# A change to a kernel

A Trainium2 kernel in raw Bass. Each change is traced through the code before it is run; then its result is given, and at the end why.

## The inputs

From the reference program:

~~~python
D_MODEL = 1024
BATCH = 1
SEQ = 2048
DEPTH = 1
CHUNK = 64
EPS = 1e-6
GLA_HEADS = 4
GLA_DK = D_MODEL // 2 // GLA_HEADS
GLA_DV = D_MODEL // GLA_HEADS
GLA_RANK = 16
GLA_TAU = 16.0
SWA_HD = 64
SWA_HEADS = D_MODEL // SWA_HD
SWA_KV_HEADS = max(SWA_HEADS // 8, 1)
WINDOW = 128
WINDOW_CHUNKS = max(WINDOW // CHUNK, 1)
ROPE_THETA = 10000.0
GLA_QK = GLA_HEADS * GLA_DK
GLA_V = GLA_HEADS * GLA_DV
SWA_Q = SWA_HEADS * SWA_HD
SWA_KV = SWA_KV_HEADS * SWA_HD
SPLITS = (GLA_QK, GLA_QK, GLA_V, GLA_RANK, GLA_V, SWA_Q, SWA_KV, SWA_KV, SWA_Q, D_MODEL, D_MODEL)
D_IN = GLA_QK + GLA_QK + GLA_V + GLA_RANK + GLA_V + SWA_Q + SWA_KV + SWA_KV + SWA_Q + D_MODEL + D_MODEL
kernel_name = "hybrid_gla_swa_sink_gated_merge"
_drawn_inputs = setup_inputs
def setup_inputs(seed: int = 0) -> dict:
    key = jax.random.key(seed)
    ks = jax.random.split(key, 16)
    f32 = jnp.float32
    x = jax.random.normal(ks[0], (BATCH, SEQ, D_MODEL), f32)
    offset = jax.random.randint(ks[1], (BATCH, 1), 0, 4096, dtype=jnp.int32)
    positions = (offset + jnp.arange(SEQ, dtype=jnp.int32)[None, :]).astype(jnp.int32)
    g_pre = 1.0 + 0.02 * jax.random.normal(ks[2], (DEPTH, D_MODEL), f32)
    w_in = jax.random.normal(ks[3], (DEPTH, D_MODEL, D_IN), f32) * D_MODEL ** -0.5
    w_decay_up = jax.random.normal(ks[4], (DEPTH, GLA_RANK, GLA_QK), f32) * GLA_RANK ** -0.5
    b_decay_up = 0.1 * jax.random.normal(ks[5], (DEPTH, GLA_QK), f32)
    g_gla = 1.0 + 0.02 * jax.random.normal(ks[6], (DEPTH, GLA_HEADS, GLA_DV), f32)
    attn_sinks = 0.5 * jax.random.normal(ks[7], (DEPTH, SWA_HEADS), f32)
    w_branch_gla = jax.random.normal(ks[8], (DEPTH, GLA_V, D_MODEL), f32) * GLA_V ** -0.5
    w_branch_swa = jax.random.normal(ks[9], (DEPTH, SWA_Q, D_MODEL), f32) * SWA_Q ** -0.5
    b_merge = 0.02 * jax.random.normal(ks[10], (DEPTH, 2 * D_MODEL), f32)
    w_out = jax.random.normal(ks[11], (DEPTH, D_MODEL, D_MODEL), f32) * D_MODEL ** -0.5
    g_post = 1.0 + 0.02 * jax.random.normal(ks[12], (DEPTH, D_MODEL), f32)
    return {"x": x, "positions": positions, "g_pre": g_pre, "w_in": w_in,
            "w_decay_up": w_decay_up, "b_decay_up": b_decay_up, "g_gla": g_gla,
            "attn_sinks": attn_sinks, "w_branch_gla": w_branch_gla, "w_branch_swa": w_branch_swa,
            "b_merge": b_merge, "w_out": w_out, "g_post": g_post}
def setup_inputs(seed=0):
    import zlib
    import numpy as np
    out = dict(_drawn_inputs(seed))
    spreads = {}
    factors = {'g_gla': 3.944, 'attn_sinks': 8.0, 'b_merge': 8.0, 'g_post': 4.081}
    for name, (base, spread) in spreads.items():
        noise = np.random.default_rng([zlib.crc32(name.encode()), seed]).standard_normal(out[name].shape)
        drawn = base * np.exp(spread * noise) if base else spread * noise
        out[name] = __import__('jax').numpy.asarray(drawn.astype(out[name].dtype))
    for name, factor in factors.items():
        out[name] = (out[name] * factor).astype(out[name].dtype)
    return out
~~~

## The kernel

This version passes the check below. Parts that the changes do not touch are left out, as marked.

~~~python
import numpy as np
import concourse.bass as bass
from concourse import mybir
from contextlib import ExitStack
from collections import namedtuple
P = 128
D = 1024
SEQ = 2048
SB = 1024
NSB = SEQ // SB
HT = SB // 2
NT = SB // P
KH = 4
HEADS_A, DK, DV = 4, 128, 256
CH = 64
HD = 64
RANK = 16
TAU = 16.0
EPS = 1e-6
# ... lines 20 to 22 left out
ORDER = ([("v", 0), ("qk", 0), ("v", 1)]
# ... lines 24 to 28 left out
NGS = len(ORDER)
NH = 29
PLAIN = 3
Group = namedtuple("Group", "n sb kind idx fast at size")
GROUPS = []
# ... lines 34 to 39 left out
NS = GROUPS[-1].at + GROUPS[-1].size
SLOT = [(g, i) for g in GROUPS for i in range(g.size)]
BASE = [GROUPS[sb * NGS].at for sb in range(NSB)]
# ... lines 43 to 61 left out
QUARTER = {"B11": 0, "B12": 1, "B21": 2, "B22": 3}
# ... lines 63 to 66 left out
    for _j, _name in enumerate(FAST_ORDER if _g.fast else PLAIN_ORDER if _g.n else FIRST_ORDER):
# ... lines 68 to 78 left out
for _sb in range(NSB):
    _h = H_SLOT[_sb]
    GA_SLOT.append(dict(A11=_h["A11"], A12=_h["S2"], A21=_h["S1"], A22=_h["S3"]))
    GB_SLOT.append(dict(A11=_h["A12"], A12=_h["A22"], A21=_h["S4"], A22=_h["A11"]))
    Y_SLOT.append(dict(A11=_h["S2"], A12=_h["S1"], A21=_h["S3"], A22=7))
    H_SLOT.append(dict(A11=_h["A22"], S2=_h["S4"], S1=_h["A11"], S3=_h["S2"], A12=_h["S1"], A22=_h["S3"],
                       S4=_h["A12"]))
QUARTERS = ("A11", "A12", "A21", "A22")
Fill = namedtuple("Fill", "n sb what name place load split free")
FILLS = []
def fill(sb, what, name, place, load, split, free):
    FILLS.append(Fill(len(FILLS), sb, what, name, place, load, split, free))
for _name in ("A11", "A12", "A21", "A22", "S1", "S2", "S4", "S3"):
    fill(0, "h", _name, H_SLOT[0][_name], -1, dict(S1=8, S2=12, S4=15, S3=8 * PLAIN - 1).get(_name, -1),
# ... lines 93 to 100 stand in the diff
        fill(_sb, "gb", _name, GB_SLOT[_sb][_name], _e + _load, _e + _split, _e + _free)
    if _sb + 1 < NSB:
        for _name, _load, _split, _free in (("A11", 60, 64, 59), ("S2", 61, 66, 62), ("S1", 68, 70, 63),
                                            ("S4", 70, 74, 58), ("S3", 76, 92, 90), ("A12", 78, 95, 91),
                                            ("A22", 96, 98, 94)):
            fill(_sb + 1, "h", _name, H_SLOT[_sb + 1][_name], _e + _load, _e + _split, _e + _free)
FILL_NO = {(f.sb, f.what, f.name): f.n for f in FILLS}
NHEAD = 8
# ... lines 109 to 111 left out
BLOB = 18
LR = (28, 29)
DECAY = {31 + 15 * t // 4: t for t in range(NT)}
KV = [GROUPS[sb * NGS + ORDER.index(("kvB", 0))].at for sb in range(NSB)]
# ... lines 116 to 122 stand in the diff
RB_JOB = 6
HPREP = {104 + 20 * j: j for j in range(KH)}
# ... lines 125 to 135 stand in the diff
        unit = 2.0 ** (np.floor(np.log2(abs(rest))) - 6)
        part = float(np.round(rest / unit) * unit)
        parts.append(part)
        rest -= part
    return parts + [float(np.float32(rest))]
COLS = dict(gpre=8, ggla=8, bmerge=16, gpost=8, inv_freq=1, half_pi=1, one=1, ind=2, ones=2, sinks=16)
# ... lines 142 to 157 left out
def build(nc, x, xq, w, wd, wlr, pos, cols, mats, out):
# ... lines 159 to 180 left out
    with ExitStack() as ctx:
# ... lines 182 to 199 left out
        tmp = [tile(f"tmp{n}", [P, HT], f32, tmp_at[n]) for n in range(2)]
# ... lines 201 to 239 left out
        ga = tile("ga", [P, 4, P], f32, m + 19 * K1)
# ... lines 241 to 246 left out
        acc = [tile(f"acc{n}", [P, HT], f32, m + 16 * K1 + 2 * K1 * n) for n in range(2)]
        tab = tile("tab", [P, 2, SB], f32, stage_at)
        v_tm = tile("v_tm", [P, 4, P], f32, stage_at + 16 * K1)
        rb = tile("rb", [P, 2, HT], f32, stage_at)
        x_tok = [tile(f"x_tok{n}", [P, D], f32, stage_at + 4 * K1 + 4 * K1 * n) for n in range(2)]
        hx = [tile(f"hx{n}", [P, HT], f32, stage_at + 4 * K1 + 2 * K1 * n) for n in range(7)]
# ... lines 253 to 256 left out
        keep = [tile(f"keep{n}", [P, 8, HT], f32, a_at[end[q]]) for n, q in enumerate(("A11", "A22"))]
        x_end = [tile("x_end0", [P, 8, HT], f32, a_at[end["S4"]]), tile("x_end1", [P, 8, HT], f32, stage_at)]
# ... lines 259 to 265 left out
        r_sm = tile("r_sm", [P, 10, NT], f32)
# ... lines 267 to 272 left out
        cs, c0 = {}, 0
# ... lines 274 to 277 left out
        pu = [ctx.enter_context(nc.psum_tensor(f"pu{b}", [P, HT], f32)) for b in range(3)]
        pm = [ctx.enter_context(nc.psum_tensor(f"pm{b}", [P, HT], f32)) for b in range(5)]
        def sem(name):
            return ctx.enter_context(nc.semaphore(name))
        const_in, pos_in, prep_in, tab_in, blob_in = (sem(n) for n in ("const_in", "pos_in", "prep_in", "tab_in",
                                                                       "blob_in"))
        xs_in = [sem(f"xs_in{q}") for q in range(4)]
        x_head_in = [sem(f"x_head_in{t}") for t in range(NT)]
        first_in = [sem(f"first_in{n}") for n in range(2)]
        raw_in = [sem(f"raw_in{n}") for n in range(2)]
        fill_ok = [sem(f"fill_in_ok{n}") for n in range(2)]
        ct_out = [sem(f"ct_out{n}") for n in range(4)]
        blob_out, tab_out, pad_out, vtm_out, gb_out, ga_out, h_out = (
            sem(n) for n in ("blob_out", "tab_out", "pad_out", "vtm_out", "gb_out", "ga_out", "h_out"))
        dw_out = [sem(f"dw_out{n}") for n in range(2)]
        swa_in = [sem(f"swa_in{n}") for n in range(2)]
        swa_v_in = [sem(f"swa_v_in{n}") for n in range(2)]
        swa_z_in = sem("swa_z_in")
        gla_in = [sem(f"gla_in{n}") for n in range(2)]
        gla_z_in = sem("gla_z_in")
        gate_in = [sem(f"gate_in{n}") for n in range(2)]
        ya_in = [sem(f"ya_in{n}") for n in range(2)]
        xt_in = [sem(f"xt_in{n}") for n in range(2)]
        hx_in = sem("hx_in")
        norm_in = [sem(f"norm_in{n}") for n in range(NORM_BUFS)]
        norm_out = [sem(f"norm_out{n}") for n in range(NORM_BUFS)]
        x_end_in = [sem(f"x_end_in{n}") for n in range(2)]
        end_out = sem("end_out")
        prod_ok, lr_ok, lg_ok, sf_ok, vtr_ok, sc_ok, pt_ok, pv_ok, tr_ok, up_ok, rd_ok, ot_ok, sum_ok, rb_ok = (
            sem(n) for n in ("prod_ok", "lr_ok", "lg_ok", "sf_ok", "vtr_ok", "sc_ok", "pt_ok", "pv_ok", "tr_ok",
                             "up_ok", "rd_ok", "ot_ok", "sum_ok", "rb_ok"))
# ... lines 309 to 315 stand in the diff
        c_ok = [sem(f"c_ok{n}") for n in range(4)]
        f_ok = [sem(f"f_ok{n}") for n in range(4)]
        plain_ok = sem("plain_ok")
        u2_ok, u4_ok, t3_ok, t1_ok, t2_ok, t4_ok, a_lo_d_ok, dve_seq, prep_d_ok, trig_ok, rstd_ok = (
            sem(n) for n in ("u2_ok", "u4_ok", "t3_ok", "t1_ok", "t2_ok", "t4_ok", "a_lo_d_ok", "dve_seq",
                             "prep_d_ok", "trig_ok", "rstd_ok"))
        h_ok, s_ok, lrk_lo_ok, log_ok, la_lo_ok, ntop_ok, p_ok, pt_d_ok, gb_ok = (
            sem(n) for n in ("h_ok", "s_ok", "lrk_lo_ok", "log_ok", "la_lo_ok", "ntop_ok", "p_ok", "pt_d_ok", "gb_ok"))
        kd_ok, st_ok, o_r_ok, ga_ok, ya_ok, yb_ok, y_ok, hx_ok, n_stt_ok = (
            sem(n) for n in ("kd_ok", "st_ok", "o_r_ok", "ga_ok", "ya_ok", "yb_ok", "y_ok", "hx_ok", "n_stt_ok"))
        w_lo_ok, a_lo_p_ok, y_lo_ok, acc_ok, n_add_ok, zero_ok, ones_ok, e_add_ok = (
            sem(n) for n in ("w_lo_ok", "a_lo_p_ok", "y_lo_ok", "acc_ok", "n_add_ok", "zero_ok", "ones_ok",
                             "e_add_ok"))
        def as_f32(ap):
            return ap.bitcast(f32)
        def flat(ap):
            return ap.rearrange("p a b -> p (a b)")
# ... lines 333 to 381 left out
        HEAD_PART = dict(A11=(xs[:, 0, :, :], h_ok, 4), A12=(xs[:, 1, :, :], h_ok, 8),
                         A21=(xs[:, 2, :, :], h_ok, 12), A22=(xs[:, 3, :, :], h_ok, 16),
# ... lines 384 to 387 left out
        def _(sp):
# ... lines 389 to 392 left out
            def load_fill(f):
# ... lines 394 to 402 left out
                if f.what == "ga":
# ... lines 404 to 411 left out
                    src = ga_d
                else:
                    sp.wait_ge(gb_out, 16 * 16 * (f.sb + 1))
                    src = gb_d
# ... lines 416 to 555 left out
            for s in range(NS + 10):
# ... lines 557 to 582 left out
                if r == BLOB:
                    if sb == 0:
# ... lines 585 to 587 left out
                        sp.wait_ge(a_lo_p_ok, FILL_NO[0, "h", "S2"] + 1)
                    else:
                        sp.wait_ge(prod_ok, BASE[1])
# ... lines 591 to 597 left out
                if s == KV[sb]:
                    if sb == 0:
                        sp.wait_ge(tab_out, 32)
                    f = FILL_NO[sb, "h", "S3" if sb == 0 else "A22"]
                    sp.wait_ge(a_lo_d_ok, f + 1)
                    sp.wait_ge(a_lo_p_ok, f + 1)
                    for k in range(2):
                        for c in range(4):
                            go(tab[c * 32:(c + 1) * 32, k, :], tab_d[k, :, sb * SB:(sb + 1) * SB], tab_in)
                if s - KV[sb] in (9, 11):
                    half = 1 if s - KV[sb] == 9 else 0
                    n = 2 * sb + 1 - half
# ... lines 610 to 617 stand in the diff
                if r - 8 in SWA:
                    job = SWA[r - 8]
                    n = 16 * sb + job
                    g, t = divmod(job, NT)
# ... lines 622 to 641 left out
                if sb == 0:
# ... lines 643 to 649 left out
                        go(x_tok[t % 2][:, :], x[SB + t * P:SB + (t + 1) * P, :], xt_in[t % 2])
                    if r + 4 in HPREP:
                        j = HPREP[r + 4]
                        sp.wait_ge(x_sq_ok, NT)
# ... lines 654 to 661 stand in the diff
                            go(h_d[name][:, j, :], hx[k][:, :], h_out)
                else:
                    if r + 4 in NORM:
                        c = NORM[r + 4]
# ... lines 666 to 670 left out
                        e_, half = c // 2, c % 2
                        go(n_raw[b][:, :], raw_d[e_ * P:(e_ + 1) * P, half * HT:(half + 1) * HT], norm_in[b])
                        go(n_x[b][:, :], xq[0, 2 * half + e_ % 2, :, e_ // 2, :], norm_in[b])
                    if r - 2 in NORM:
                        c = NORM[r - 2]
                        b = c % NORM_BUFS
                        e_, half = c // 2, c % 2
                        sp.wait_ge(n_add_ok, c + 1)
                        go(out[e_ * P:(e_ + 1) * P, half * HT:(half + 1) * HT], n_raw[b][:, :], norm_out[b])
                    if e == 65:
                        sp.wait_ge(prod_ok, YBASE[1] + 64)
                        for half in range(2):
# ... lines 683 to 693 stand in the diff
            for c in ct_out:
                sp.wait_ge(c, 16 * len(STORED))
            sp.wait_ge(pad_out, 32)
            sp.wait_ge(end_out, 16 * 16)
        @block.tensor
        def _(pe):
            tr = nc.tensor.transpose
            def mm(dst, weights, moving, start=True, stop=True, again=False):
                if again:
                    return nc.tensor.matmul(dst, weights, moving, start=start, stop=stop, skip_group_check=True)
                return nc.tensor.matmul(dst, weights, moving, start=start, stop=stop)
            def fill_ready(sb, what, name):
                n = FILL_NO[sb, what, name]
                pe.wait_ge(a_lo_d_ok, n + 1)
                pe.wait_ge(a_lo_p_ok, n + 1)
# ... lines 709 to 744 left out
            def product(s):
# ... lines 746 to 766 left out
                bank = pu[bank_of(g, i)]
# ... lines 768 to 770 left out
                for j in range(KH):
                    if g.kind == "out" and g.idx == 0:
                        pe.wait_ge(y_lo_ok, 16 * g.sb + 4 * j + QUARTERS.index(name) + 1)
                    for k, (wgt, tok) in enumerate(((w_hi, a_hi), (w_hi, a_lo), (w_lo, a_hi))):
                        ins = mm(bank[:, :], wgt[n][:, j, :], tok[place][:, j, :],
                                 start=begin and j == 0 and k == 0, stop=finish and j == KH - 1 and k == 2,
                                 again=g.fast)
                ins.then_inc(prod_ok, 1)
            def first_product(g, i, name, col, begin, finish):
                f = FILL_NO[0, "h", name]
                n, place = OPERAND_NO[0, col], H_SLOT[0][name]
                bank = pu[bank_of(g, i)]
# ... lines 783 to 822 left out
            def decay_sums(n):
                pe.wait_ge(la_lo_ok, n + 1)
                pe.wait_ge(dw_ok, n)
                pe.wait_ge(vtm_ok, 2 * (n // NT + 1))
                b = n % 2
                for k, part in enumerate((la_hi, la_lo)):
                    mm(pm[4][:, :], blob[:, LATER0:NBLOB], part[b][:, :], start=k == 0, stop=k == 1)
                for h in range(HEADS_A):
                    ins = mm(pm[b][:, 2 * h:2 * h + 2], log_a[b][:, h * DK:(h + 1) * DK], cs["ind"])
                ins.then_inc(sf_ok, 1)
# ... lines 833 to 911 left out
                ins.then_inc(ot_ok, 1)
            def out_sums(sb, half, bank):
                pe.wait_ge(acc_ok, 14 * sb + 12 + 2 * half)
                for t in range(4):
# ... lines 916 to 921 stand in the diff
                             .broadcast_to([P, P]), ident[:, :])
                ins.then_inc(rb_ok, 1)
            pe.wait_ge(const_in, 32)
            for s in range(NS):
# ... lines 926 to 929 left out
                if sb and r in (SUMS, SUMS + 1):
                    out_sums(sb - 1, r - SUMS, pm[4])
                if r in LR:
# ... lines 933 to 940 stand in the diff
                    value_transposes(sb, 0)
                if r - 4 in SWA:
                    prob_transposes(16 * sb + SWA[r - 4])
# ... lines 944 to 958 left out
                    out_transposes(16 * sb + GLA[r - 6])
                if s == NS - 2:
                    out_sums(NSB - 1, 0, pm[0])
# ... lines 962 to 969 stand in the diff
        def _(act):
            A = nc.scalar.activation
            seq = {"n": 0}
            def link(ins):
                seq["n"] += 1
                ins.then_inc(act_seq, 1)
                act.wait_ge(act_seq, seq["n"])
            def split_w(o):
                if o.name in QUARTER:
                    raw_there(act, o.g, QUARTER[o.name])
                    src = w_raw[o.g.n % 2][:, QUARTER[o.name], :]
                else:
                    done, src = {"T3": (t3_ok, t3), "T1": (t1_ok, t1), "T2": (t2_ok, t2), "T4": (t4_ok, t2)}[o.name]
                    act.wait_ge(done, fast_no(o.g) + 1)
                    src = src[:, :]
                if o.n >= NWB:
                    act.wait_ge(prod_ok, OPERANDS[o.n - NWB].end + 1)
                A(flat(w_hi[o.n % NWB][:, :, :]), src, ACT.Copy).then_inc(w_hi_ok, 1)
            def split_fill(f):
                if f.n >= NHEAD:
                    k = (f.n - NHEAD) % 2
                    act.wait_ge(fill_ok[k], 16 * ((f.n - NHEAD) // 2 + 1))
                    src = fill_in[k]
                else:
                    src, done, value = HEAD_PART[f.name]
# ... lines 995 to 1021 left out
            for s in range(NS + 10):
# ... lines 1023 to 1025 left out
                if s == PREP:
                    act.wait_ge(prep_in, 48)
                    A(wd_hi[:, :], wd_raw[:, :], ACT.Copy).then_inc(prep_a_ok, 1)
                    act.wait_ge(prep_d_ok, 1)
                    A(lr_w[:, :, 0:RANK], lr_raw[:, :, :], ACT.Copy).then_inc(prep_a_ok, 1)
                    A(later_f[:, :], later_raw[:, :], ACT.Copy).then_inc(prep_a_ok, 1)
                if s == TRIG_END:
                    act.wait_ge(trig_ok, TRIG)
                    A(tmp[1][:, :], tmp[0][:, :], ACT.Sin).then_inc(sin_ok, 1)
                    A(r_abs[:, :], r_abs[:, :], ACT.Sin, scale=-1.0, bias=cs["half_pi"]).then_inc(sin_ok, 1)
                if r in LR:
                    half = LR.index(r)
                    act.wait_ge(lr_ok, 2 * sb + half + 1)
                    if sb:
                        act.wait_ge(y_ok, 16 * sb)
                    A(lrk[0:96, half * HT:(half + 1) * HT], pm[half][0:96, :], ACT.Copy).then_inc(lrk_hi_ok, 1)
                if s == KV[sb] + 3:
                    act.wait_ge(tab_in, 16 * 8 * (sb + 1))
# ... lines 1044 to 1051 stand in the diff
                    A(log_a[n % 2][:, :], pm[4][:, :], ACT.Exp, scale=1.0 / TAU).then_inc(dw_ok, 1)
                if r - 2 in DECAY:
                    n = NT * sb + DECAY[r - 2]
                    act.wait_ge(log_ok, n + 1)
                    act.wait_ge(sf_ok, max(n - 1, 0))
                    A(la_hi[n % 2][:, :], log_a[n % 2][:, :], ACT.Copy).then_inc(la_hi_ok, 1)
                if r in DECAY:
                    n = NT * sb + DECAY[r]
# ... lines 1060 to 1064 left out
                    A(t_[:, :], t_[:, :], ACT.Ln, bias=cs["one"]).then_inc(soft_ok, 1)
                if s - KV[sb] in (7, 9):
# ... lines 1067 to 1070 left out
                    A(flat(v_tm[:, :, :]), pm[4][:, :], ACT.Copy, scale=0.25).then_inc(vtm_ok, 1)
                if r - 4 in SWA:
# ... lines 1073 to 1075 left out
                    A(flat(prob_t[:, 0:4, :]), pm[2][:, :], ACT.Copy).then_inc(pt_a_ok, 1)
# ... lines 1077 to 1116 left out
                if g and g.fast:
# ... lines 1118 to 1125 left out
                    if g.kind in ("zA", "zB"):
                        for tile_n, lag in ((3, 3), (0, 4), (2, 5), (1, 6)):
                            if i == lag:
# ... lines 1129 to 1138 left out
                                src = ct[tile_n] if tile_n else pu[0]
                                A(tmp[1 if tile_n < 2 else 0][:, :], src[:, :], ACT.Tanh,
                                  scale=0.5).then_inc(tanh_ok, 1)
                    elif g.kind in ("mA", "mB"):
                        e0 = 2 * g.idx + (8 if g.kind == "mB" else 0)
                        for tile_n, lag in ((3, 3), (0, 4), (2, 5), (1, 6)):
                            if i == lag:
# ... lines 1146 to 1150 left out
                                else:
                                    act.wait_ge(prod_ok, s + 1)
                                    ct_free(act, g, 0)
                                    A(ct[0][:, :], pu[0][:, :], ACT.Tanh, scale=0.5, bias=bias).then_inc(c_ok[0], 1)
                    elif i == 4:
# ... lines 1156 to 1159 left out
                        A(ct[0][:, :], pu[0][:, :], ACT.Copy).then_inc(c_ok[0], 1)
                elif g and ((g.n and i % 2) or (not g.n and i % 4 > 1)):
                    c = i // 2 if g.n else 2 * (i // 4) + i % 2
                    bank = pu[bank_of(g, i)]
                    if g.n < PLAIN:
                        act.wait_ge(prod_ok, s + 1)
                        ct_free(act, g, c)
                        A(ct[c][:, :], bank[:, :], ACT.Copy).then_inc(plain_ok, 1)
                    elif g.kind == "out":
                        act.wait_ge(prod_ok, s + 1)
                        half, e = c // 2, 2 * g.idx + c % 2
                        if e == 0:
                            act.wait_ge(y_ok, 16 * (g.sb + 1))
                            A(acc[half][:, :], bank[:, :], ACT.Square)
                        else:
# ... lines 1175 to 1181 stand in the diff
                            ct_free(act, g, c)
                            dst = ct[c][:, :]
                        A(dst, bank[:, :], ACT.Copy).then_inc(out_ok, 1)
                for c in range(4):
                    g = step(s, 2 * c + 2)
                    if g and g.kind == "yB":
                        number = 16 * g.sb + 4 * g.idx + c
                        act.wait_ge(y_ok, number + 1)
                        place = Y_SLOT[g.sb][QUARTERS[c]]
                        A(a_hi[place][:, g.idx, :], ct[c][:, :], ACT.Copy).then_inc(y_hi_ok, 1)
# ... lines 1192 to 1194 left out
        def _(dve):
            V = nc.vector
            TT, TS, STT = V.tensor_tensor, V.tensor_scalar, V.scalar_tensor_tensor
            seq = {"n": 0}
            prep = {"n": 0}
            def link(ins):
                seq["n"] += 1
                ins.then_inc(dve_seq, 1)
                dve.wait_ge(dve_seq, seq["n"])
# ... lines 1204 to 1215 left out
            def rstd(mean, t, y, done):
                link(TS(t.bitcast(i32), mean.bitcast(i32), 1, None, ALU.arith_shift_right))
                link(TS(y.bitcast(i32), t.bitcast(i32), -1, 0x5F3759DF, ALU.mult, ALU.add))
                for k in range(NEWTON):
                    link(STT(t, y, -0.5, mean, ALU.mult, ALU.mult))
                    link(TT(t, t, y, ALU.mult))
                    ins = STT(y, t, 1.5, y, ALU.add, ALU.mult)
                    if k == NEWTON - 1:
                        ins.then_inc(done, 1)
                    else:
                        link(ins)
            def split_fill(f):
                dve.wait_ge(a_hi_ok, 2 * f.n + 1)
                src = fill_in[(f.n - NHEAD) % 2] if f.n >= NHEAD else HEAD_PART[f.name][0]
# ... lines 1230 to 1235 stand in the diff
            def head_rstd(half):
                c = slice(4 * half, 4 * half + 4)
                bank = pm[2 * half]
                dve.wait_ge(sq_head_ok, 4 * half + 4)
                link(TS(bank[:, 0:4], r_sm[:, 8, c], 1.0 / D, EPS, ALU.mult, ALU.add))
                rstd(bank[:, 0:4], bank[:, 4:8], r_sm[:, 5, c], rstd_ok)
            def head_quarter(q):
# ... lines 1243 to 1245 left out
                for j in range(KH):
                    k = 2 * j + o
                    STT(xs[:, q, j, :], xs[:, q, j, :], cs["gpre"][:, k:k + 1], pm[2 * half + 1][:, :],
                        ALU.mult, ALU.mult).then_inc(h_ok, 1)
            def head_sum(name):
# ... lines 1251 to 1257 left out
                for f in fills:
                    dve.wait_ge(a_lo_d_ok, FILL_NO[0, "h", f] + 1)
                    dve.wait_ge(a_lo_p_ok, FILL_NO[0, "h", f] + 1)
                for part in range(2):
                    js = slice(2 * part, 2 * part + 2)
                    TT(flat(dst[:, js, :]), flat(a[:, js, :]), flat(b[:, js, :]), op).then_inc(s_ok, 1)
            def turn(g, half, o):
# ... lines 1265 to 1267 left out
                dve.wait_ge(cos_ok, 2 * (g.sb + 1))
# ... lines 1269 to 1277 left out
                TT(tmp[o][rows, :], x_[rows, :], tab[rows, 1, half * HT:(half + 1) * HT], ALU.mult)
                link(TT(x_[rows, :], x_[rows, :], pm[2 + half][rows, :], ALU.mult))
            def turned(g, half):
                x1, x2 = ct[2 * half], ct[2 * half + 1]
# ... lines 1282 to 1287 stand in the diff
            link(TS(nsink[:, :], cs["sinks"], -1.0, None, ALU.mult))
            head_rstd(0)
            head_quarter(0)
            split_fill(FILLS[0])
# ... lines 1292 to 1298 left out
            for s in range(NS + 10):
# ... lines 1300 to 1423 left out
                if r - 6 in GLA:
                    n = 16 * sb + GLA[r - 6]
                    pr = n % 16 // NT
# ... lines 1427 to 1430 left out
                    for e in range(4):
                        ins = STT(ga[:, e, :], pm[1][:, e * P:(e + 1) * P], gate_g[:, 4 * pr + e:4 * pr + e + 1],
                                  z_g[:, e, :], ALU.mult, ALU.mult)
                    ins.then_inc(ga_ok, 1)
# ... lines 1435 to 1454 stand in the diff
                    c = NORM[r]
                    b = c % NORM_BUFS
                    dve.wait_ge(norm_in[b], 32 * (c // NORM_BUFS + 1))
                    dve.wait_ge(rb_sb_ok, 4)
                    STT(n_raw[b][:, :], n_raw[b][:, :], cs["gpost"][:, c // 2:c // 2 + 1], rb[:, c % 2, :],
                        ALU.mult, ALU.mult).then_inc(n_stt_ok, 1)
                g, i = at(s)
                z = g is not None and g.kind in ("zA", "zB")
                if g and g.fast:
                    n = fast_no(g)
                    early = g.n % NGS == group_no(0, "kvB", 0) + 1
                    if i == 1:
                        dve.wait_ge(prod_ok, s + 1)
                        dve.wait_ge(p1_ok, n + 1)
                        TT(u2[:, :], u2[:, :], pu[1][:, :], ALU.add).then_inc(u2_ok, 1)
                    elif i == 2:
# ... lines 1471 to 1475 left out
                        TT(ct[3][:, :], u2[:, :], pu[2][:, :], ALU.add).then_inc(u4_ok, 1)
                    elif i == 3:
                        dve.wait_ge(prod_ok, s + 1)
                        dve.wait_ge(u4_ok, n + 1)
                        TT(ct[3][:, :], ct[3][:, :], pu[1][:, :], ALU.add).then_inc(c_ok[3], 1)
# ... lines 1481 to 1490 left out
                elif g and i % 2:
                    c = i // 2
                    number = 16 * g.sb + 4 * g.idx + c
                    bank = pu[bank_of(g, i)]
                    if g.kind in ("yA", "yB"):
# ... lines 1496 to 1503 left out
                        else:
# ... lines 1505 to 1507 left out
                            TT(ct[c][:, :], tmp[c % 2][:, :], ya[c % 2][:, :], ALU.add).then_inc(y_ok, 1)
                for half, o, lag in ((1, 1, 4), (1, 0, 5), (1, None, 6), (0, 0, 7), (0, 1, 8), (0, None, 9)):
                    g = step(s, lag)
                    if g and g.kind in ROPED:
                        if o is None:
                            turned(g, half)
                        else:
                            if lag == 4:
                                dve.wait_ge(acc_ok, 14 * g.sb)
                            turn(g, half, o)
                for tile_n, lag in ((3, 4), (0, 5), (2, 6), (1, 7)):
                    g = step(s, lag)
                    if g and g.kind in ("zA", "zB"):
# ... lines 1521 to 1523 left out
                        if tile_n:
                            STT(ct[tile_n][:, :], t_[:, :], 1.0, ct[tile_n][:, :], ALU.add, ALU.mult) \
                                .then_inc(f_ok[tile_n], 1)
                        else:
                            ct_free(dve, g, 0)
                            STT(ct[0][:, :], t_[:, :], 1.0, pu[0][:, :], ALU.add, ALU.mult).then_inc(c_ok[0], 1)
                if s in SPLIT_AT:
                    split_fill(SPLIT_AT[s])
                if s == NS - 2 or s == NS:
                    half = 0 if s == NS - 2 else 1
                    bank = pm[2 * half]
                    c = slice(4 * half, 4 * half + 4)
# ... lines 1536 to 1541 stand in the diff
                    for e in range(8):
# ... lines 1543 to 1552 stand in the diff
            TT = G.tensor_tensor
            def split_w(o):
                pool.wait_ge(w_hi_ok, o.n + 1)
                if o.name in QUARTER:
                    src = w_raw[o.g.n % 2][:, QUARTER[o.name], :]
                else:
                    src = {"T3": t3, "T1": t1, "T2": t2, "T4": t2}[o.name][:, :]
# ... lines 1560 to 1565 stand in the diff
                TT(flat(lo[:, 2:4, :]), flat(src[:, 2:4, :]), as_f32(flat(hi[:, 2:4, :])), ALU.subtract) \
                    .then_inc(a_lo_p_ok, 1)
            G.memset(zeros[:, :], 0.0).then_inc(zero_ok, 1)
            G.memset(state[:, :, :], 0.0).then_inc(zero_ok, 1)
# ... lines 1570 to 1577 left out
            for s in range(NS + 10):
# ... lines 1579 to 1583 left out
                for ahead, name in ((7, "T3"), (6, "T1"), (5, "T2"), (2, "T4")):
                    g, i = at(s + ahead)
                    if g and g.fast and i == 0 and not col_sums_on_vector(g):
                        col_sum_waits(pool, g, name)
                        col_sum(TT, g, name)
                for c in range(4):
                    g = step(s, 2 * c + 2)
                    if g and g.kind == "yB":
                        number = 16 * g.sb + 4 * g.idx + c
                        pool.wait_ge(y_hi_ok, number + 1)
                        place = Y_SLOT[g.sb][QUARTERS[c]]
                        TT(a_lo[place][:, g.idx, :], ct[c][:, :], as_f32(a_hi[place][:, g.idx, :]), ALU.subtract) \
                            .then_inc(y_lo_ok, 1)
# ... lines 1597 to 1602 stand in the diff
                        pool.wait_ge(acc_ok, 14 * g.sb + adds)
                        TT(acc[half][:, :], acc[half][:, :], tmp[c % 2][:, :], ALU.add).then_inc(acc_ok, 1)
                if sb and r in NORM:
                    c = NORM[r]
                    b = c % NORM_BUFS
                    pool.wait_ge(n_stt_ok, c + 1)
                    TT(n_raw[b][:, :], n_raw[b][:, :], n_x[b][:, :], ALU.add).then_inc(n_add_ok, 1)
# ... lines 1610 to 1616 stand in the diff
TRIG = 20
INS = ["x", "xq", "w", "wd", "wlr", "pos", "cols", "mats"]
def kernel(x, positions, g_pre, w_in, w_decay_up, b_decay_up, g_gla, attn_sinks,
           w_branch_gla, w_branch_swa, b_merge, w_out, g_post):
# ... lines 1621 to 1623 left out
    first = dict(qA=0, kA=512, vA=1024, lr=2048, zA=2064, qB=3088, kB=4112, vB=4240, zB=4368, mA=5392, mB=6416)
    w = np.zeros((NGS, P, 4, KH, P), np.float32)
    f = np.arange(HD // 2)
    for n, (kind, j) in enumerate(ORDER):
        src = {"yA": wa, "yB": wb, "out": wo}.get(kind, w_in)
        two = np.arange(2 * P).reshape(2, P)
        if kind == "qk":
            part = np.stack([first["qA"] + j * DK + np.arange(DK), first["kA"] + j * DK + np.arange(DK)])
        elif kind == "v":
            part = first["vA"] + j * 2 * P + two
        elif kind == "qB":
            part = np.stack([np.concatenate([first["qB"] + (4 * j + h) * HD + o * (HD // 2) + f for h in range(4)])
                             for o in range(2)])
        elif kind == "kvB":
            part = np.stack([np.concatenate([first["kB"] + h * HD + o * (HD // 2) + f for h in range(2)]
                                            + [first["vB"] + o * HD + np.arange(HD)]) for o in range(2)])
        elif kind in ("zA", "zB", "mA", "mB"):
            part = first[kind] + j * 2 * P + two
        else:
            part = j * 2 * P + two
# ... lines 1644 to 1678 left out
~~~

## The check

Each version is built for the chip and then run in the instruction-level simulator with its race detector on. The run must end, and the outputs must be finite and agree with the reference within bounds. A version can fail by a data race, a semaphore race, a deadlock, NaN or inf, wrong values, a read of memory that it has not written, or a refusal by the build. The simulator fills memory that was never written with NaN and refuses most reads of bytes that still belong to an earlier tile.

## Change 1, to the kernel above

~~~diff
--- before.py
+++ after.py
@@ -93,8 +93,8 @@
          8 * PLAIN - 2 if _name == "S3" else -1)
 for _sb in range(NSB):
     _e = YBASE[_sb]
-    for _name, _load, _split, _free in (("A11", -10, -6, -7), ("A12", -9, -5, -6), ("A21", -1, 1, -5),
-                                        ("A22", 0, 2, -4)):
+    for _name, _load, _split, _free in (("A11", -10, -6, -7), ("A12", -9, -5, -6), ("A21", -3, 0, -5),
+                                        ("A22", -2, 1, -4)):
         fill(_sb, "ga", _name, GA_SLOT[_sb][_name], _e + _load, _e + _split, _e + _free)
     for _name, _load, _split, _free in (("A11", 8, 11, -3), ("A12", 11, 14, -2), ("A21", 14, 17, -1),
                                         ("A22", 17, 27, 26)):
@@ -116,7 +116,7 @@
 SWA = {69 + 4 * n: n for n in range(16)}
 SWA_Z = {first + (4 if n else 6): n for first, n in SWA.items()}
 GLA = {135 + 4 * n: n for n in range(16)}
-SUMS = 6
+SUMS = 9
 SQUARES = {78 + 2 * t: t for t in range(NT)}
 RSTD = 94
 RB = {97: 0, 101: 1}
@@ -125,11 +125,15 @@
 NORM = {104 + 5 * x: x for x in range(16)}
 GATE_BUFS = 2
 NORM_BUFS = 3
+END_P = ([0, 1, 2, 3, 4], [0, 1, 2, 3, 4, 5])
+END_D = ([7, 5, 6], [6, 7])
 def col_sums_on_vector(g):
-    return True
+    return g.n % NGS <= 9
 def rel(s):
     sb = 1 if s >= BASE[1] else 0
-    return sb, s - BASE[sb]
+    return sb, s - BASE[sb] + sb * (8 * PLAIN - 7 * PLAIN)
+def low_on_vector(f):
+    return (f.what == "h" and f.sb > 0) or (f.what == "ga" and f.name[1] == "2")
 def two_pi_parts(n):
     rest, parts = 2 * np.pi, []
     for _ in range(n - 1):
@@ -309,7 +313,7 @@
         w_hi_ok, p1_ok, tanh_ok, a_hi_ok, y_hi_ok, sq_head_ok, prep_a_ok, sin_ok, lrk_hi_ok, act_seq = (
             sem(n) for n in ("w_hi_ok", "p1_ok", "tanh_ok", "a_hi_ok", "y_hi_ok", "sq_head_ok", "prep_a_ok",
                              "sin_ok", "lrk_hi_ok", "act_seq"))
-        cos_ok = sem("cos_ok")
+        cos_ok, sq_end_ok = sem("cos_ok"), sem("sq_end_ok")
         soft_ok, la_hi_ok, dw_ok, vtm_ok, exp_ok, pt_a_ok, vt_ok, o_sq_ok, o_n_ok, out_ok, rb_sb_ok, x_sq_ok = (
             sem(n) for n in ("soft_ok", "la_hi_ok", "dw_ok", "vtm_ok", "exp_ok", "pt_a_ok", "vt_ok", "o_sq_ok",
                              "o_n_ok", "out_ok", "rb_sb_ok", "x_sq_ok"))
@@ -610,8 +614,8 @@
                     sp.wait_ge(vtm_ok, n + 1)
                     t0 = CH + sb * SB + half * HT
                     go(vb_d[t0:t0 + HT, :].rearrange("(t p) c -> p t c", p=P), v_tm[:, :, :], vtm_out)
-                if r - 5 in DECAY:
-                    t = DECAY[r - 5]
+                if r - 6 in DECAY:
+                    t = DECAY[r - 6]
                     sp.wait_ge(dw_ok, NT * sb + t + 1)
                     t0 = sb * SB + t * P
                     go(dw_d[t0:t0 + P, :], log_a[t % 2][:, :], dw_out[t % 2])
@@ -654,8 +658,8 @@
                         sp.wait_ge(h_out, 16 * 7 * j)
                         for q in range(4):
                             go(hx[q][:, :], xq[1, q, :, j, :], hx_in)
-                    if r - 3 in HPREP:
-                        j = HPREP[r - 3]
+                    if r - 8 in HPREP:
+                        j = HPREP[r - 8]
                         for n, (name, k) in enumerate((("A11", 0), ("A12", 1), ("S3", 2), ("A22", 3), ("S1", 4),
                                                        ("S2", 5), ("S4", 6))):
                             sp.wait_ge(hx_ok, 8 * j + 8)
@@ -683,11 +687,11 @@
                             for o in range(2):
                                 go(x_end[half][:, o:8:2, :], xq[1, 2 * half + o], x_end_in[half])
             for half in range(2):
-                for e_ in range(8):
-                    if half == 0 or e_ % 2:
-                        sp.wait_ge(n_add_ok, 16 + (8 + e_ // 2 if half else e_) + 1)
+                for e_ in END_P[half] + END_D[half]:
+                    if e_ in END_P[half]:
+                        sp.wait_ge(n_add_ok, 16 + len(END_P[0]) * half + END_P[half].index(e_) + 1)
                     else:
-                        sp.wait_ge(e_add_ok, e_ // 2 + 1)
+                        sp.wait_ge(e_add_ok, len(END_D[0]) * half + END_D[half].index(e_) + 1)
                     go(out[e_ * P:(e_ + 1) * P, SB + half * HT:SB + (half + 1) * HT], keep[half][:, e_, :], end_out)
             for b in range(NORM_BUFS):
                 sp.wait_ge(norm_out[b], 16 * len(range(b, 16, NORM_BUFS)))
@@ -916,6 +920,18 @@
                     c = 2 * (4 * half + t)
                     ins = mm(bank[:, c:c + 2], acc[half][:, t * P:(t + 1) * P], cs["ones"])
                 ins.then_inc(sum_ok, 1)
+            def end_sums(last):
+                if last:
+                    pe.wait_ge(sq_end_ok, 1)
+                else:
+                    pe.wait_ge(acc_ok, 14 * NSB - 1)
+                for t in range(4):
+                    c = 2 * (4 + t)
+                    src = tmp[1] if last else acc[1]
+                    ins = mm(pm[2][:, c:c + 2], src[:, t * P:(t + 1) * P], cs["ones"], start=not last, stop=last,
+                             again=True)
+                if last:
+                    ins.then_inc(sum_ok, 1)
             def spread_rstd(bank, half, width):
                 for t in range(4):
                     ins = mm(bank[:, t * P:(t + 1) * P], r_sm[:, 5, 4 * half + t:4 * half + t + 1]
@@ -933,8 +949,8 @@
                     low_rank(sb, LR.index(r))
                 if r in DECAY:
                     decay_logits(NT * sb + DECAY[r])
-                if r - 4 in DECAY:
-                    decay_sums(NT * sb + DECAY[r - 4])
+                if r - 5 in DECAY:
+                    decay_sums(NT * sb + DECAY[r - 5])
                 if s - KV[sb] == 7:
                     value_transposes(sb, 1)
                 if s - KV[sb] == 9:
@@ -962,8 +978,9 @@
                 if s == NS - 1:
                     pe.wait_ge(rstd_ok, 5)
                     spread_rstd(pm[1], 0, 4)
+                    end_sums(False)
                 product(s)
-            out_sums(NSB - 1, 1, pm[2])
+            end_sums(True)
             pe.wait_ge(rstd_ok, 6)
             spread_rstd(pm[3], 1, 4)
         @block.scalar
@@ -1044,8 +1061,8 @@
                     act.wait_ge(st_ok, 16 * sb)
                     for half in range(2):
                         A(pm[2 + half][:, :], tab[:, 0, half * HT:(half + 1) * HT], ACT.Copy).then_inc(cos_ok, 1)
-                if r - 4 in DECAY:
-                    n = NT * sb + DECAY[r - 4]
+                if r - 5 in DECAY:
+                    n = NT * sb + DECAY[r - 5]
                     act.wait_ge(sf_ok, n + 1)
                     A(decay_s[:, :, n % NT, :], pm[n % 2][:, 0:8].rearrange("p (h c) -> p h c", h=HEADS_A), ACT.Exp,
                       scale=1.0 / TAU)
@@ -1175,7 +1192,9 @@
                             number = 4 * g.idx + c
                             adds = sum(1 for m in range(number - 1) if m not in (0, 2)) if number > 2 else 0
                             act.wait_ge(acc_ok, 14 * g.sb + adds)
-                            A(tmp[c % 2][:, :], bank[:, :], ACT.Square)
+                            ins = A(tmp[c % 2][:, :], bank[:, :], ACT.Square)
+                            if s == NS - 1:
+                                ins.then_inc(sq_end_ok, 1)
                         if g.sb == NSB - 1:
                             dst = keep[half][:, e, :]
                         else:
@@ -1230,6 +1249,11 @@
                 hi, lo = a_hi[f.place], a_lo[f.place]
                 TT(flat(lo[:, 0:2, :]), flat(src[:, 0:2, :]), as_f32(flat(hi[:, 0:2, :])), ALU.subtract) \
                     .then_inc(a_lo_d_ok, 1)
+                if low_on_vector(f):
+                    dve.wait_ge(a_hi_ok, 2 * f.n + 2)
+                    dve.wait_ge(a_lo_p_ok, f.n)
+                    TT(flat(lo[:, 2:4, :]), flat(src[:, 2:4, :]), as_f32(flat(hi[:, 2:4, :])), ALU.subtract) \
+                        .then_inc(a_lo_p_ok, 1)
             def col_sums(g, name):
                 col_sum_waits(dve, g, name)
                 col_sum(TT, g, name)
@@ -1282,6 +1306,11 @@
                 rows = slice(0, HD) if g.kind == "kvB" else slice(0, P)
                 TT(x1[rows, :], x1[rows, :], tmp[1][rows, :], ALU.subtract).then_inc(f_ok[2 * half], 1)
                 TT(x2[rows, :], x2[rows, :], tmp[0][rows, :], ALU.add).then_inc(f_ok[2 * half + 1], 1)
+            def end_add(half, e):
+                k = keep[half][:, e, :]
+                dve.wait_ge(x_end_in[half], 32)
+                dve.wait_ge(n_stt_ok, 16 + 8 * half + e + 1)
+                TT(k, k, x_end[half][:, e, :], ALU.add).then_inc(e_add_ok, 1)
             dve.wait_ge(const_in, 32)
             TS(gate_g[:, :], cs["ggla"], 0.25 * DK ** -0.5, None, ALU.mult)
             TS(half_b[:, :], cs["bmerge"], 0.5, None, ALU.mult)
@@ -1435,20 +1464,23 @@
                 if sb == 0:
                     for j in range(KH):
                         first = {v: k for k, v in HPREP.items()}[j]
-                        if r == first - 1:
+                        if r in range(first - 1, first + 3):
+                            q = r - first + 1
+                            k = 2 * j + q % 2
                             dve.wait_ge(hx_in, 16 * 4 * (j + 1))
                             dve.wait_ge(rb_sb_ok, 2)
-                            for q in range(4):
-                                k = 2 * j + q % 2
-                                STT(hx[q][:, :], hx[q][:, :], cs["gpre"][:, k:k + 1], rb[:, q // 2, :],
-                                    ALU.mult, ALU.mult).then_inc(hx_ok, 1)
-                        if r == first:
+                            STT(hx[q][:, :], hx[q][:, :], cs["gpre"][:, k:k + 1], rb[:, q // 2, :],
+                                ALU.mult, ALU.mult).then_inc(hx_ok, 1)
+                        if r == first + 3:
                             dve.wait_ge(hx_ok, 8 * j + 4)
                             TT(hx[4][:, :], hx[2][:, :], hx[3][:, :], ALU.add).then_inc(hx_ok, 1)
+                        if r == first + 4:
+                            dve.wait_ge(hx_ok, 8 * j + 5)
                             TT(hx[2][:, :], hx[0][:, :], hx[2][:, :], ALU.subtract).then_inc(hx_ok, 1)
-                        if r == first + 1:
+                        if r == first + 5:
                             dve.wait_ge(hx_ok, 8 * j + 6)
                             TT(hx[5][:, :], hx[4][:, :], hx[0][:, :], ALU.subtract).then_inc(hx_ok, 1)
+                        if r == first + 6:
                             dve.wait_ge(hx_ok, 8 * j + 7)
                             TT(hx[6][:, :], hx[1][:, :], hx[5][:, :], ALU.subtract).then_inc(hx_ok, 1)
                 elif r in NORM:
@@ -1536,6 +1568,9 @@
                     dve.wait_ge(sum_ok, 2 * (NSB - 1) + half + 1)
                     link(TS(bank[:, 16:20], bank[:, 8 * half:8 * half + 8:2], 1.0 / D, EPS, ALU.mult, ALU.add))
                     rstd(bank[:, 16:20], bank[:, 20:24], r_sm[:, 5, c], rstd_ok)
+                    if half:
+                        for e in END_D[0][1:]:
+                            end_add(0, e)
                 if s == NS - 1 or s == NS:
                     half = 0 if s == NS - 1 else 1
                     dve.wait_ge(rb_ok, 6 + half + 1)
@@ -1543,10 +1578,8 @@
                         k = keep[half][:, e, :]
                         STT(k, k, cs["gpost"][:, e:e + 1], pm[2 * half + 1][:, :], ALU.mult, ALU.mult) \
                             .then_inc(n_stt_ok, 1)
-                        if half and e % 2 == 0:
-                            dve.wait_ge(x_end_in[half], 32)
-                            dve.wait_ge(n_stt_ok, 16 + 8 * half + e + 1)
-                            TT(k, k, x_end[half][:, e, :], ALU.add).then_inc(e_add_ok, 1)
+                    for e in END_D[half][:1 + half]:
+                        end_add(half, e)
         @block.gpsimd
         def _(pool):
             G = nc.gpsimd
@@ -1560,6 +1593,9 @@
                 TT(flat(w_lo[o.n % NWB][:, :, :]), src, as_f32(flat(w_hi[o.n % NWB][:, :, :])), ALU.subtract) \
                     .then_inc(w_lo_ok, 1)
             def split_fill(f):
+                if low_on_vector(f):
+                    return
+                pool.wait_ge(a_lo_p_ok, f.n)
                 pool.wait_ge(a_hi_ok, 2 * f.n + 2)
                 src = fill_in[(f.n - NHEAD) % 2] if f.n >= NHEAD else HEAD_PART[f.name][0]
                 hi, lo = a_hi[f.place], a_lo[f.place]
@@ -1597,6 +1633,8 @@
                     g = step(s, 2 * c + 1)
                     if g and g.kind == "out" and 2 * g.idx + c % 2:
                         number = 4 * g.idx + c
+                        if g.sb == NSB - 1 and number == 15:
+                            continue
                         adds = sum(1 for m in range(number) if m not in (0, 2))
                         half = c // 2
                         pool.wait_ge(out_ok, 16 * g.sb + number + 1)
@@ -1610,7 +1648,7 @@
                 if s == NS - 1 or s == NS:
                     half = 0 if s == NS - 1 else 1
                     pool.wait_ge(x_end_in[half], 32)
-                    for e in range(half, 8, 1 + half):
+                    for e in END_P[half]:
                         pool.wait_ge(n_stt_ok, 16 + 8 * half + e + 1)
                         TT(keep[half][:, e, :], keep[half][:, e, :], x_end[half][:, e, :], ALU.add) \
                             .then_inc(n_add_ok, 1)
~~~

### Trace

1. The hunks, in the diff's order.
 - `ga` fills `A21`/`A22`: loads move from -1/0 to -3/-2, splits from 1/2 to 0/1. Buffers `fill_in`, `a_hi`, `a_lo`.
 - `SUMS` goes 6 to 9; `END_P`, `END_D` are new; `col_sums_on_vector` becomes `g.n % NGS <= 9`; `rel` adds 3 in block 1; `low_on_vector` is new.
 - New semaphore `sq_end_ok`.
 - SP: `dw` store goes from lag 5 to 6, `hx` store from 3 to 8, final output waits are renumbered.
 - PE: `end_sums` on `pm[2]` columns 8..15; `decay_sums` goes from lag 4 to 5; the last `out_sums` is replaced.
 - ACT: decay exponentials go to lag 5; the last Square increments `sq_end_ok`.
 - DVE: second half of `split_fill`, `end_add`, `hx` work spread over eight steps, end adds.
 - Pool: `split_fill` skips or waits, add number 15 is skipped, end adds follow `END_P`.

2. `rel` and `SUMS`. Fast groups take 7 slots. Group 0 to 2 of block 0 take 8 each, so later groups of block 1 sat 3 slots earlier relative to its base. The term `sb * (8 * PLAIN - 7 * PLAIN)` is 3, which makes r line up with block 0. `out_sums` for block 0 needs r = 9, so s = BASE[1] + 6, the same slot as with the old 6. Block 1 starts at r = 3, and the first printed key, `SUMS`, is 9. Nothing printed is skipped.

3. `ga` loads. Can SP ask for `ga_d` before it has issued the store? The last `GLA` job is at 195. With 8-slot y and out groups, the y phase starts at r = 24 + 26*7 = 206 in both blocks. The new `A21` load is at r = 203. The former version loaded at r = 202 in block 1 (phase start 203, minus 1), with the store already issued, so 203 is later than a position that worked. Split at 206 precedes the first second-half product, at slot 210. Closed as far as the order shows.

4. `decay_sums` lag. Keys are 31, 34, 38, 42, 46, 49, 53, 57. Sums(0) run at 36, sums(7) at 62. Tile n+2 comes 7 or 8 slots after tile n, so `log_a[n % 2]` and `pm[n % 2]` are reused after lag 5, and the `dw` store at lag 6 also precedes. ACT `la_hi` waits `sf_ok` for `max(n - 1, 0)`, i.e. tile n-2, whose sums are at D+5 against D+9 or later. The exponential at lag 5 waits `sf_ok` n+1, made by PE in the same slot, and PE waits only `dw_ok` n from the previous tile. No cycle.

5. `a_lo_p_ok` now has two incrementing engines. Can a wait be met by different increments? DVE issues `dve.wait_ge(a_lo_p_ok, f.n)` before its `TT`, and Pool issues `pool.wait_ge(a_lo_p_ok, f.n)` before its own, so increment n+1 always follows increment n. Example at the ga fills: Pool `A11` at -6, DVE `A12` at -5, Pool `A21` at 0, DVE `A22` at 1. Then block-1 `h` fills at 64 to 98 are all DVE, after Pool's gb `A22` at 27. Splits rise with f.n, so no cross wait points forward. The bytes `lo[:, 2:4]` are free because DVE waits `a_hi_ok` 2n+2, made by ACT on the same place.

6. Column sums. Groups above 9 go to Pool by the existing `col_sum_waits(pool, g, name)`. The helper and the slots of `split_w` are left out, so no fault is established here.

7. `hx`. Per j the increments are 4 STT plus 4 TT = 8, matching `8 * j + 8`. The second TT overwrites `hx[2]`, read by the first, and now waits `8 * j + 5`; the next waits 6, then 7. The last runs at first+6, the store at first+8, the next load at first+16 waiting `h_out` 112*(j+1). Holds.

8. End adds. Pool adds 5 tiles in half 0 and 6 in half 1; SP waits `16 + 5 * half + index + 1`. DVE adds 7 at NS-1, then 5, 6, then 6, 7 at NS: counts 1 to 5, matching `3 * half + index + 1`. Stores total 16, `end_out` 256. Each `end_add` waits for `n_stt_ok` and `x_end_in`. Holds.

9. `acc` at the end. Tiles 1 and 3 to 15 give 14 adds; without 15 the last block ends at 27. `end_sums(False)` waits `14 * NSB - 1` = 27, which includes tile 14, added at NS-3. Tile 15's square goes to `tmp[1]`; ACT waits for 26 adds first, so tile 13's square in that buffer is consumed. PE waits `sq_end_ok` 1 before reading. `sum_ok` reaches 4, the value DVE waits for. Ordering is sound.

10. Does the addition inside `pm[2]` happen? `end_sums(False)` issues, with `start=True` each:
 - t=0: columns 8:10
 - t=1: columns 10:12
 - t=2: columns 12:14
 - t=3: columns 14:16
 All four are open groups (`stop=False`) in one bank and the same partitions. The Trainium skill's PSUM page states that a first matmul clears the written-bits of the whole 2 KiB bank over the quadrants written, not just its own columns, and that data stays. After t=1 the bits of 8:10 are clear; after t=3 only 14:16 are set.

11. `end_sums(True)` runs the same columns with `start=False`. By the same page, a clear bit means overwrite. Columns 8:14 receive only the sum of tile e=7; columns 14:16 add properly. `product(s)` between the calls writes a `pu` bank and does not restore bits. Does a check refuse it? The earlier `out_sums` was one matmul per column pair with default start and stop, so it never depended on retained bits.

12. Effect. DVE reads `bank[:, 8 * half:8 * half + 8:2]`, i.e. columns 8, 10, 12, 14, times 1/D. For t = 0, 1, 2 the mean square covers 128 of 1024 features, about an eighth of the truth, so `rstd` is about 2.8 times too large. It is finite and positive, so no NaN. 384 tokens of the last half get their gated branch scaled by about 2.8, far beyond rounding.

13. Weighing. The semaphore counts and orders traced in 3 to 9 close; the column-sum helper is unseen. The PSUM fault is certain on every schedule, because the four starts are in program order on one engine. The forecast is a run that ends with finite but wrong outputs in tokens 1536 to 1919.

Verdict before the run: it gives wrong values (chance of passing: 8 in 100).

### Result

The version failed with a data race.

~~~text
RaceCondition: Single-core race (core 0)
READ(keep1_175) without proper synchronization with prior op WRITE(keep1_175) which is Activation instruction #1482, but this READ is only synchronized with Activation instructions through #1481.
Prior Instruction I-16911 : ACT Activation out=[dt.float32@keep1_175_set+3584:[[4096, 128], [1, 512]]] in=[dt.float32@pu2_set:[[512, 128], [1, 512]], 0, 1, 0] func=ActivationFunctionType.Copy  update:S[out_ok]++1
Current Instruction I-21532 : DVE TensorScalarPtr out=[dt.float32@keep1_175_set+3584:[[4096, 128], [1, 512]]] in=[dt.float32@keep1_175_set+3584:[[4096, 128], [1, 512]], dt.float32@col_s_180_set+39:[[63, 128], [1, 1]], dt.float32@pm3_set:[[512, 128], [1, 512]]] op0=AluOpType.mult reverse0=False op1=AluOpType.mult reverse1=False apply_transpose=False is_tensor_scalar_addr=False is_scalar_tensor_tensor=True is_tensor_tensor_scan=False negate_second_output=False  update:S[n_stt_ok]++1
~~~

## Trying a fix

DVE I-21532 scales `keep[1][:, 7, :]` (offset 3584) while ACT's copy I-16911, #1482, is covered only through #1481. For tile 15 ACT issues the Square with `sq_end_ok`, then the Copy with `out_ok`. Before, Pool's add waited `out_ok` 32 and passed the order on through `acc_ok`, `sum_ok` and `rb_ok`. The `continue` for number 15 removes that wait, and `pe.wait_ge(sq_end_ok, 1)` covers the Square alone. DVE, the reader, must wait `out_ok` 16 * NSB; moving the increment would delay the sums. Half 0 stays covered: 26 adds include number 13. Apart from the race, steps 10 to 12 found the repeated `start` in `pm[2]`; only the first matmul may clear the bank's bits.

~~~diff
--- before.py
+++ after.py
@@ -929,5 +929,5 @@
                     c = 2 * (4 + t)
                     src = tmp[1] if last else acc[1]
-                    ins = mm(pm[2][:, c:c + 2], src[:, t * P:(t + 1) * P], cs["ones"], start=not last, stop=last,
+                    ins = mm(pm[2][:, c:c + 2], src[:, t * P:(t + 1) * P], cs["ones"], start=not last and t == 0, stop=last,
                              again=True)
                 if last:
@@ -1575,4 +1575,6 @@
                     half = 0 if s == NS - 1 else 1
                     dve.wait_ge(rb_ok, 6 + half + 1)
+                    if half:
+                        dve.wait_ge(out_ok, 16 * NSB)
                     for e in range(8):
                         k = keep[half][:, e, :]
~~~

`out_ok` rises 16 times per block, so 32 is its final count and covers the last Copy, which waits for nothing DVE does at `NS`; no deadlock follows. In `pm[2]` the t=0 start clears the bank's bits, t=1 to 3 overwrite their disjoint columns, and the last four matmuls add. The risk is a simulator that clears fewer bits than the bank, or a further race in the last adds. Both look smaller than the two faults cured. Chance of passing: 85 in 100.

The patched version passed the check.

The pass confirms that both hunks together satisfy the check; the version was not run on a chip. No run tested the `start` hunk alone, so it rests on the PSUM rule. The patch cures the race and keeps the early sums in `pm[2]`. All eight half 1 scalings now wait for the last Copy, though tiles 0 to 6 were already ordered.

## Why change 1 failed

The message gives the rule: a read needs an ordering with the prior write, and an increment on an earlier instruction of that engine does not cover a later one. Before the change, the skipped add's wait supplied that ordering. On a chip nothing but elapsed time orders the pair. The Copy would likely finish during the long rstd chain, so harm from this race is unclear (not run).

The trace in hindsight. Step 9 went wrong. It followed `pe.wait_ge(sq_end_ok, 1)` as protection for `tmp[1]` and ended "Ordering is sound", without asking what else the removed add had ordered.

Step 8 repeated the omission. It checked `n_stt_ok` and `x_end_in` for the later adds, not who had written `keep` before the STT. Step 13's claim that the orders close is therefore false, and so is its forecast of a run that ends: the race detector stopped it.

Step 4's phrase "PE waits only `dw_ok` n" is incomplete: `decay_sums` also waits for `la_lo_ok` and `vtm_ok`. The patched version ran to its end with the same waits, so the conclusion that there is no cycle stands.

Step 5's example misreads `low_on_vector`. The test `f.name[1] == "2"` looks at the first digit, so it is true for `A21` and `A22`: Pool splits `A11` and `A12`, and DVE splits `A21` and `A22`. Its argument about the order of the increments does not depend on this.

Steps 10 to 12 describe a separate fault that the Trainium skill's PSUM page supports: four open starts in one bank clear each other's bits. The run stopped at the race, so the wrong values were never seen in a run.

To carry over. When a change drops an instruction or moves a signal to an earlier instruction on the same engine, list every buffer whose later readers or writers relied on the old wait, including those the dropped instruction never touched.
